# A change to a kernel

A Trainium2 kernel in raw Bass. Each change is traced through the code before it is run; then its result is given, and at the end why.

## The inputs

From the reference program:

~~~python
D_MODEL = 1024
BATCH = 1
SEQ = 1024
DEPTH = 1
MIX_WIDTH = D_MODEL
ATTN_WIDTH = MIX_WIDTH // 2
RET_WIDTH = MIX_WIDTH - ATTN_WIDTH
HEAD_DIM = 64
N_Q_HEADS = ATTN_WIDTH // HEAD_DIM
N_KV_HEADS = 2
GQA_GROUP = N_Q_HEADS // N_KV_HEADS
WINDOW = 128
BLOCK = 128
RET_HEADS = 4
RET_DK = RET_WIDTH // RET_HEADS
RET_DV = RET_WIDTH // RET_HEADS
CHUNK = 128
D_FF = 4 * D_MODEL
EPS = 1e-6
NEG_INF = -1e30
IN_SPLITS = (ATTN_WIDTH, N_KV_HEADS * HEAD_DIM, N_KV_HEADS * HEAD_DIM, RET_HEADS * RET_DK, RET_HEADS * RET_DK, RET_HEADS * RET_DV, RET_WIDTH)
IN_WIDTH = ATTN_WIDTH + 2 * N_KV_HEADS * HEAD_DIM + 2 * RET_HEADS * RET_DK + RET_HEADS * RET_DV + RET_WIDTH
kernel_name = 'hybrid_swa_sink_retention_adaln_block'
_drawn_inputs = setup_inputs
def setup_inputs(seed: int = 0) -> dict:
    key = jax.random.key(seed)
    ks = jax.random.split(key, 14)
    f32 = jnp.float32
    def normal(k, shape, scale):
        return jax.random.normal(k, shape, f32) * scale
    return {
        'x': normal(ks[0], (BATCH, SEQ, D_MODEL), 1.0),
        'c': normal(ks[1], (BATCH, D_MODEL), 1.0),
        'norm1_g': 1.0 + normal(ks[2], (DEPTH, D_MODEL), 0.05),
        'norm2_g': 1.0 + normal(ks[3], (DEPTH, D_MODEL), 0.05),
        'w_ada': normal(ks[4], (DEPTH, D_MODEL, 6 * D_MODEL), 0.5 * D_MODEL ** -0.5),
        'b_ada': normal(ks[5], (DEPTH, 6 * D_MODEL), 0.02),
        'w_in': normal(ks[6], (DEPTH, D_MODEL, IN_WIDTH), D_MODEL ** -0.5),
        'q_norm_g': 1.0 + normal(ks[7], (DEPTH, HEAD_DIM), 0.05),
        'k_norm_g': 1.0 + normal(ks[8], (DEPTH, HEAD_DIM), 0.05),
        'sinks': normal(ks[9], (DEPTH, N_Q_HEADS), 0.5),
        'ret_norm_g': 1.0 + normal(ks[10], (DEPTH, RET_WIDTH), 0.05),
        'w_out': normal(ks[11], (DEPTH, MIX_WIDTH, D_MODEL), MIX_WIDTH ** -0.5),
        'w_mlp1': normal(ks[12], (DEPTH, D_MODEL, D_FF), D_MODEL ** -0.5),
        'w_mlp2': normal(ks[13], (DEPTH, D_FF, D_MODEL), D_FF ** -0.5),
    }
def setup_inputs(seed=0):
    import zlib
    import numpy as np
    out = dict(_drawn_inputs(seed))
    spreads = {}
    factors = {'norm1_g': 3.787,
     'q_norm_g': 8.0,
     'k_norm_g': 8.0,
     'sinks': 200.0,
     'ret_norm_g': 7.364,
     'norm2_g': 8.0}
    for name, (base, spread) in spreads.items():
        noise = np.random.default_rng([zlib.crc32(name.encode()), seed]).standard_normal(out[name].shape)
        drawn = base * np.exp(spread * noise) if base else spread * noise
        out[name] = __import__('jax').numpy.asarray(drawn.astype(out[name].dtype))
    for name, factor in factors.items():
        out[name] = (out[name] * factor).astype(out[name].dtype)
    return out
~~~

## The kernel

This version passes the check below. Parts that the changes do not touch are left out, as marked.

~~~python
from contextlib import ExitStack
import concourse.bass as bass
from concourse import mybir
F32 = mybir.dt.float32
F32R = mybir.dt.float32r
ALU = mybir.AluOpType
ACT = mybir.ActivationFunctionType
AX_X = mybir.AxisListType.X
P = 128
D = 1024
S = 1024
KT = D // P
NB = S // P
HALF = 512
HEAD = 64
NQ, NKV = 8, 2
GQA = NQ // NKV
RH = 4
FF = 4 * D
EPS = 1e-6
IN_W = 2816
TK, TV, TQ, RQ, RK, RG, RV = 0, 1, 2, 6, 10, 14, 18
N_PROJ = IN_W // P
N_OUT = D // P
# ... lines 25 to 27 left out
T_A = N_PROJ
# ... lines 29 to 33 left out
C_ID, C_ONE, C_BLK, C_DIST, C_DEC, C_QDEC, C_KDEC = 0, 128, 256, 384, 640, 1152, 1664
C_CHUNK = 1668
C_W = 1672
V_C, V_BADA, V_N1, V_N2, V_RET, V_QG, V_KG, V_ROWS = 0, 8, 56, 64, 72, 76, 77, 78
# ... lines 38 to 54 left out
def hybrid_layer(nc, x, c, norm1_g, norm2_g, w_ada, b_ada, w_in, q_norm_g, k_norm_g, sinks,
                 ret_norm_g, w_out, w_mlp1, w_mlp2, consts, x_spill, out):
    ctx = ExitStack()
    with ctx:
        KB = 1024
        BASE = 16512
        ACTS, REG, WTS, TMP = BASE, BASE + 64 * KB, BASE + 160 * KB, BASE + 184 * KB
        def at(name, shape, off, dt=F32):
            return nc.alloc_sbuf_tensor_at(name, [P] + shape, dt, offset=off)
# ... lines 64 to 69 left out
        hid_lo = at("hid_lo", [KT, S], REG + 64 * KB, F32R)
        w_raw = at("w_raw", [2, KT, P], WTS)
        w_hi = at("w_hi", [2, KT, P], WTS + 8 * KB, F32R)
        w_lo = at("w_lo", [2, KT, P], WTS + 16 * KB, F32R)
        cst = at("cst", [C_W], TMP)
        small = {}
        o = TMP + C_W * 4
        for name, *shape in (("vec", V_ROWS), ("ct", KT), ("ada", 6 * KT), ("a1", KT), ("a2", KT), ("qg8", 1), ("eps", 1),
                             ("ss", NB), ("sd8", NB), ("rs8", NB), ("sink", NQ), ("nsink", NQ),
                             ("mx", 2, 4), ("nm", 2, 4), ("es", 2, 4), ("ex", 2, 4), ("den", 2, 4), ("rd", 2, 4),
                             ("bn", RH, 6), ("mv", RH, 2), ("rsd", RH), ("rri", RH), ("nmr", RH)):
            small[name] = at(name, list(shape), o)
            o += (shape[0] * (shape[1] if len(shape) > 1 else 1) * 4 + 31) // 32 * 32
        vec, ct, ada, a1, a2, qg8, eps, ss, sd8, rs8, sink, nsink = (
            small[k] for k in ("vec", "ct", "ada", "a1", "a2", "qg8", "eps", "ss", "sd8", "rs8", "sink", "nsink"))
# ... lines 85 to 87 left out
        assert TMPB + 16 * KB <= 229368, TMPB + 16 * KB - 229368
        xin = at("xin", [XS, D], REG)
        xt = at("xt", [KT, S], REG + 44 * KB)
        acc = at("acc", [4 * D], REG + 80 * KB)
        wada1 = [at(f"wada1_{k}", [2 * D], off) for k, off in enumerate(
            [REG + (4 * XS + 8 * i) * KB for i in range(3)] + [REG + 88 * KB] + [ACTS + 8 * i * KB for i in range(4)])]
        wada2 = at("wada2", [2, D], REG)
        diag = at("diag", [NB, P], TMPB)
        sqj = at("sqj", [2, D], TMPB + 4 * KB)
        vrow = at("vrow", [P], TMPB + 12 * KB)
        sqb = at("sqb", [2, HALF], TMPB)
        sdq = at("sdq", [2, HALF], TMPB + 4 * KB)
        riq = at("riq", [2, HALF], TMPB + 8 * KB)
        pr = [at("pr0", [GQA, 2 * P], TMPB), at("pr1", [GQA, 2 * P], TMPB + 4 * KB)]
        prt = at("prt", [2, GQA * P], TMPB + 8 * KB)
        vnat = at("vnat", [NB, P], TMPB + 12 * KB)
# ... lines 104 to 109 stand in the diff
        rvl = at("rvl", [RH, P], TMPB + 14 * KB)
        wo_hi = at("wo_hi", [N_OUT, HK, P], REG + 32 * KB, F32R)
        wo_lo = at("wo_lo", [N_OUT, HK, P], REG + 48 * KB, F32R)
        sq2 = at("sq2", [2, HALF], REG + 80 * KB)
        sqa = at("sqa", [2, HALF], REG + 84 * KB)
        sd2 = at("sd2", [2, HALF], REG + 88 * KB)
        rinv2 = at("rinv2", [2, HALF], REG + 92 * KB)
        ht2 = at("ht2", [2, HALF], REG + 64 * KB)
        rel = at("rel", [S], TMPB)
        rsq = at("rsq", [S], TMPB + 4 * KB)
        fin = at("fin", [S], TMPB + 8 * KB)
        ost = [at("ost0", [NB, P], TMPB + 12 * KB), at("ost1", [NB, P], TMPB)]
        ps = ctx.enter_context(nc.psum_tensor("ps", [P, 8, HALF], F32))
        ident = cst[:, C_ID:C_ID + P]
        ones = cst[:, C_ONE:C_ONE + P]
        blk = cst[:, C_BLK:C_BLK + P]
        dist = cst[:, C_DIST:C_DIST + 2 * P]
        HALVES = [slice(0, HALF), slice(HALF, S)]
        def flat(ap):
            return ap.rearrange("p a b -> p (a b)")
        def bank_pair(slot):
            return flat(ps[:, 2 * slot:2 * slot + 2, :])
        def tile_of(tensor, m):
            return flat(tensor[:, bass.ds(m, 1), :])
        def tokens(n):
            return slice(n * P, (n + 1) * P)
        def sem(name):
            return ctx.enter_context(nc.semaphore(name))
        s_cst, s_vrow, s_sink = sem("consts_loaded"), sem("vectors_loaded"), sem("sinks_loaded")
        s_c, s_id = sem("c_loaded"), sem("identity_loaded")
        s_xin = [sem(f"x_loaded_{n}") for n in range(NB)]
        s_wada1 = [sem(f"w_ada1_loaded_{k}") for k in range(KT + 1)]
        s_wada2 = [sem(f"w_ada2_loaded_{i}") for i in range(2)]
        s_raw = [sem("raw_loaded_0"), sem("raw_loaded_1")]
        s_spill, s_out = sem("x_spilled"), [sem("out_stored_0"), sem("out_stored_1")]
        s_last = sem("last_tile_stored")
        s_back = [sem(f"x_back_{m}") for m in range(KT)]
# ... lines 147 to 153 stand in the diff
        s_hn, s_v1, s_hi1, s_act1, s_act1p = (sem("x_over_rms"), sem("modulated"), sem("modulated_hi"),
                                              sem("modulated_lo_by_vector"), sem("modulated_lo_by_pool"))
        s_dve = sem("vector_step")
        s_sqb, s_qss, s_sdq, s_riq, s_qn = (sem("qk_squares"), sem("qk_sums"), sem("qk_sd"), sem("qk_rms_inverse"),
                                            sem("qk_normed"))
        s_gate, s_last0 = sem("ret_gate_ready"), sem("last_proj_first_half_done")
        s_vtr, s_vn = sem("v_transposed"), sem("v_natural")
        s_sc, s_add, s_nm, s_exp, s_pn = (sem("scores_done"), sem("scores_biased"), sem("neg_max_ready"),
                                          sem("exp_done"), sem("probs_ready"))
        s_pt, s_pe, s_pv, s_ao = (sem("probs_transposed"), sem("probs_t_ready"), sem("attention_done"),
                                  sem("attention_stored"))
        s_ahi, s_amix = sem("attention_hi"), sem("attention_split")
        s_rt, s_rvn, s_kdn = sem("ret_kv_transposed"), sem("ret_v_natural"), sem("ret_k_natural")
        s_in, s_inn, s_qd = sem("inner_done"), sem("inner_decayed"), sem("q_decayed")
        s_o, s_kv, s_st = sem("ret_out_done"), sem("ret_kv_done"), sem("state_ready")
        s_var, s_rsd, s_nmr, s_on = sem("ret_var"), sem("ret_sd"), sem("ret_norm_terms"), sem("ret_normed")
        s_ot, s_rvl, s_rhi, s_rmix = sem("ret_transposed"), sem("ret_gated"), sem("ret_hi"), sem("ret_split")
        s_sq2, s_sqa, s_ss2, s_sd2 = sem("x1_squares"), sem("x1_squares_summed"), sem("x1_sums"), sem("x1_sd")
        s_h2, s_hi2, s_act2 = sem("normed2"), sem("normed2_hi"), sem("normed2_split")
        s_rsq, s_hih, s_hid = sem("relu_squared"), sem("hidden_hi"), sem("hidden_ready")
        s_half, s_ftr, s_ost = sem("last_half_done"), sem("final_transposed"), sem("out_staged")
        out_t = out[0].rearrange("(b p) n -> p b n", p=P)
        block = ctx.enter_context(nc.Block())
        def wait(eng, s, v):
            if not isinstance(v, int) or v > 0:
                eng.wait_ge(s, v)
        def wait_used(eng, t, mlp=False):
            if mlp or (isinstance(t, int) and t >= T_M):
                eng.wait_ge(s_mmm, t - (T_M - 1))
            elif t >= T_A:
                eng.wait_ge(s_mma, 3 if t == T_A else 2 * min(t - T_A + 1, N_OUT))
# ... lines 185 to 198 left out
        NU = NB * NKV
# ... lines 200 to 207 left out
        def _(sp):
            sp.dma_start(vrow[V_C:V_C + KT, :], c.rearrange("b (t p) -> (b t) p", p=P)).then_inc(s_c, 16)
            sp.dma_start(cst[:, 0:C_ONE], consts[:, 0:C_ONE]).then_inc(s_id, 16)
# ... lines 211 to 230 left out
            for t in range(T_M):
                wait(sp, s_wlo, t - 1)
                if TQ <= t < TQ + GQA:
                    for g in range(NKV):
                        col = (t - TQ) * HEAD
                        sp.dma_start(w_raw[:, t % 2, :, g * HEAD:(g + 1) * HEAD],
                                     w_in_q[:, :, g, col:col + HEAD]).then_inc(s_raw[t % 2], 16)
                elif t < N_PROJ:
                    col = NQ * HEAD + t * P if t < TQ else (t + RH) * P if RG <= t < RV else (
                        t - RH) * P if t >= RV else t * P
                    load(t % 2, w_in_k[:, :, col:col + P])
                elif t < T_B:
                    for g in range(NKV):
                        sp.dma_start(w_raw[g * HEAD:(g + 1) * HEAD, t % 2, 0:HK, :],
                                     w_out_q[g][:, :, tokens(t - T_A)]).then_inc(s_raw[t % 2], 16)
                else:
                    load(t % 2, w_out_r[:, :, tokens(t - T_B)], HK)
                if t == 1:
                    sp.dma_start(cst[:, C_ONE:], consts[:, C_ONE:]).then_inc(s_cst, 16)
            for q in range(QUARTERS):
                for first, src in ((T_M + q * 2 * KT, w1_k[:, :, q * D:(q + 1) * D]),
                                   (T_M + (q * 2 + 1) * KT, w2_k[:, q, :, :])):
                    with sp.Fori(0, KT // 2) as i:
                        for s in range(2):
                            sp.wait_ge(s_wlo, i * 2 + (first + s - 1))
                            load(s, src[:, :, bass.ds(i * 2 * P + s * P, P)])
            for half in range(2):
                sp.wait_ge(s_ost, KT + half)
                blocks = slice(half * NB // 2, (half + 1) * NB // 2)
                sp.dma_start(out_t[:, blocks, tokens(KT - 1)], ost[1][:, blocks, :]).then_inc(s_last, 16)
            sp.wait_ge(s_last, 32)
        @block.gpsimd
        def _(pool):
            pool.dma_start(vrow[V_BADA:V_BADA + 48, :], b_ada.rearrange("l (t p) -> (l t) p", p=P)).then_inc(s_vrow, 16)
            pool.dma_start(vrow[V_N1:V_N1 + KT, :], norm1_g.rearrange("l (t p) -> (l t) p", p=P)).then_inc(s_vrow, 16)
            pool.dma_start(vrow[V_N2:V_N2 + KT, :], norm2_g.rearrange("l (t p) -> (l t) p", p=P)).then_inc(s_vrow, 16)
            pool.dma_start(vrow[V_RET:V_RET + RH, :], ret_norm_g.rearrange("l (t p) -> (l t) p", p=P)).then_inc(s_vrow, 16)
            for row, g in ((V_QG, q_norm_g), (V_KG, k_norm_g)):
# ... lines 269 to 274 stand in the diff
                                   ALU.subtract).then_inc(s_wlo, 1)
            for u in range(3, 2 * KT, 4):
                half, k = divmod(u, KT)
                cols = HALVES[half]
# ... lines 279 to 302 left out
            pool.wait_ge(s_sc, NU)
            back(2)
            def q_decayed(n):
                wait(pool, s_o, n)
                pool.tensor_tensor(qd[:, :, :], proj[:, RQ:RQ + RH, tokens(n)],
# ... lines 308 to 318 stand in the diff
                for m in range(KT):
                    u = half * KT + m
                    pool.wait_ge(s_sq2, u + 1)
                    if m:
# ... lines 323 to 326 left out
            for m in range(KT - 1):
                pool.wait_ge(s_ost, m + 1)
                pool.dma_start(out_t[:, :, tokens(m)], ost[m % 2][:, :, :]).then_inc(s_out[m % 2], 16)
# ... lines 330 to 332 left out
        def _(pe):
            def passes(bank, wh, wl, hi, lo, first, last):
                pe.matmul(bank, wh, hi, start=first, stop=False)
                pe.matmul(bank, wh, lo, start=False, stop=False)
                return pe.matmul(bank, wl, hi, start=False, stop=last)
            def chain(bank, slot, hi, lo, cols, ks, koff=0, before=None, wh=w_hi, wl=w_lo):
                for k in range(ks):
                    if before is not None:
                        before(k)
                    mm = passes(bank, wh[:, slot, k, :], wl[:, slot, k, :], hi[:, koff + k, cols], lo[:, koff + k, cols],
                                k == 0, k == ks - 1)
                return mm
            pe.wait_ge(s_c, 16)
            pe.wait_ge(s_id, 16)
            pe.transpose(ps[:, 6, 0:KT], vrow[V_C:V_C + KT, :], cst[0:KT, C_ID:C_ID + KT]).then_inc(s_vt, 1)
            for n in range(NB + 1):
                if n < NB:
                    pe.wait_ge(s_xin[n], 16)
                    wait(pe, s_xt, n - 1)
# ... lines 352 to 354 left out
                if n:
                    pe.wait_ge(s_diag, n)
                    wait(pe, s_hn, n - 2)
                    if n == 2:
                        pe.wait_ge(s_ct, 1)
                    for k in range(KT):
                        mm = pe.matmul(ps[:, 4 + 2 * ((n - 1) % 2) + k // 4, tokens(k % 4)],
                                       xin[:, (n - 1) % XS, tokens(k)], diag[:, n - 1, :], start=True, stop=True)
                    mm.then_inc(s_hnp, 1)
            pe.wait_ge(s_vrow, 16 * 8)
            pe.wait_ge(s_hn, NB)
            pe.transpose(ps[:, 7, 0:V_ROWS], vrow[0:V_ROWS, :], cst[0:V_ROWS, C_ID:C_ID + V_ROWS]).then_inc(s_vt, 1)
# ... lines 367 to 375 left out
            def qk_sums(tile):
                i = 0 if tile == TK else tile - TQ + 1
                for half in range(2):
                    u = 2 * i + half
                    pe.wait_ge(s_sqb, u + 1)
                    wait(pe, s_sdq, u - 1)
                    pe.matmul(ps[:, 4 + half, :], blk, sqb[:, half, :], start=True, stop=True).then_inc(s_qss, 1)
            def turn_v():
                pe.wait_ge(s_evp, TV + 1)
# ... lines 385 to 387 left out
            def scores(u):
# ... lines 389 to 393 left out
                wait(pe, s_add, u)
                for p in range(GQA):
                    mm = pe.matmul(ps[:, 4 + p // 2, (p % 2) * 256 + lo:(p % 2) * 256 + 256],
                                   proj[rows, TQ + p, tokens(n)],
                                   proj[rows, TK, (n - 1) * P + lo:(n + 1) * P], start=True, stop=True)
                mm.then_inc(s_sc, 1)
            def probs_turn(u):
                blocks = (0, 1) if u >= NKV else (1,)
                pe.wait_ge(s_pn, u + 1)
                wait(pe, s_ao, u)
# ... lines 404 to 407 left out
                tr.then_inc(s_pt, 1)
            def attend(u):
# ... lines 410 to 413 left out
                for b in ((0, 1) if n else (1,)):
                    mm = pe.matmul(ps[g * HEAD:(g + 1) * HEAD, 6, :], vnat[:, n - 1 + b, g * HEAD:(g + 1) * HEAD],
                                   prt[:, b, :], start=(b == 0 or n == 0), stop=(b == 1))
                mm.then_inc(s_pv, 1)
            pe.wait_ge(s_wlo, 2)
# ... lines 419 to 437 left out
            for t in range(2, N_PROJ):
                slot, u = t % 2, t - T_ATT
                pe.wait_ge(s_wlo, t + 1)
                pe.wait_ge(s_evp, t - 1)
                for half in range(2):
                    def before(k):
# ... lines 444 to 447 left out
                        if (half, k) == (0, 4) and t in ADA_TURN:
# ... lines 449 to 451 left out
                            wait(pe, s_ao, u - 1)
# ... lines 453 to 455 left out
                    mm = chain(ps[:, 2 * slot + half, :], slot, act_hi, act_lo, HALVES[half], KT, 0, before)
                    if (t, half) == (N_PROJ - 1, 0):
                        mm.then_inc(s_last0, 1)
                mm.then_inc(s_mmp, 1)
# ... lines 460 to 463 left out
            def ret_in(n):
                wait(pe, s_kdn, n)
                wait(pe, s_rvn, n)
                for h in range(RH):
                    pe.transpose(ps[:, 2, tokens(h)], proj[:, RK + h, tokens(n)], ident)
                for h in range(RH):
                    tr = pe.transpose(ps[:, 3, tokens(h)], proj[:, RV + h, tokens(n)], ident)
                tr.then_inc(s_rt, 1)
                wait(pe, s_inn, n)
                if n == 0:
                    pe.wait_ge(s_add, NU)
                for h in range(RH):
# ... lines 476 to 495 stand in the diff
            def ret_turn(n):
                pe.wait_ge(s_on, n + 1)
                wait(pe, s_rvl, n)
                for h in range(RH):
                    tr = pe.transpose(ps[:, 7, tokens(h)], onr[:, h, :], ident)
                tr.then_inc(s_ot, 1)
            for i, (m, half) in enumerate(OUT_A):
                if half == 0 or i < 4:
                    pe.wait_ge(s_wlo, T_A + m + 1)
                if i == 0:
                    pe.wait_ge(s_evp, N_PROJ - 1)
                wait(pe, s_eva, i - 1)
                def before(k):
                    if m == 0:
                        pe.wait_ge(s_amix, half * HK + k + 1)
                chain(ps[:, i % 2, :], m % 2, act_hi, act_lo, HALVES[half], HK, 0, before).then_inc(s_mma, 1)
                if i == 0:
                    pe.wait_ge(s_evp, N_PROJ)
                    ret_in(0)
# ... lines 515 to 525 stand in the diff
            def x1_sums(half):
                pe.wait_ge(s_sqa, (half + 1) * KT)
                wait(pe, s_sd2, half)
                pe.matmul(ps[:, 4, :], ones, sqa[:, half, :], start=True, stop=True).then_inc(s_ss2, 1)
            for b in range(2 * N_OUT):
                half, m = divmod(b, N_OUT)
                if half == 0:
                    pe.wait_ge(s_wlo, T_B + m + 1)
                if b < 2:
                    pe.wait_ge(s_eva, 2 * N_OUT - 1 + b)
                elif b < 4:
                    pe.wait_ge(s_kdn if b == 2 else s_rvn, NB)
                wait(pe, s_evb, b - 3)
                if b == 0:
                    pe.wait_ge(s_rmix, NB // 2)
                if b == N_OUT:
                    pe.wait_ge(s_rmix, NB)
                def before(k):
                    if (b, k) == (N_OUT + 1, 1):
                        x1_sums(0)
                chain(ps[:, b % 4, :], m, act_hi, act_lo, HALVES[half], HK, HK, before, wo_hi, wo_lo).then_inc(s_mmb, 1)
                if b == 2:
                    ret_turn(NB - 1)
            def product(t, slot, hi, lo, before=None):
                pe.wait_ge(s_wlo, t + 1)
                pe.wait_ge(s_evm, t - (T_M + 1))
                for half in range(2):
                    mm = chain(ps[:, 2 * slot + half, :], slot, hi, lo, HALVES[half], KT, 0,
                               (lambda k: before(half, k)) if before else None)
                mm.then_inc(s_mmm, 1)
            for half in range(2):
                for s in range(2):
# ... lines 558 to 562 left out
                    if half == 0:
                        pe.wait_ge(s_wlo, T_M + s + 1)
                        if s == 0:
                            pe.wait_ge(s_evb, 2 * N_OUT - 3)
                    if (half, s) == (0, 1):
                        pe.wait_ge(s_evb, 2 * N_OUT)
                    mm = chain(ps[:, 2 * s + half, :], s, act_hi, act_lo, HALVES[half], KT, 0, before)
                    if half == 1:
                        mm.then_inc(s_mmm, 1)
# ... lines 572 to 583 left out
            def turn(m, halves=(0, 1), evacuated=0):
                pe.wait_ge(s_evm, m + (N_TILES - KT - T_M + 1 + evacuated))
                wait(pe, s_ost, m)
# ... lines 587 to 597 left out
            pe.wait_ge(s_wlo, N_TILES)
# ... lines 599 to 608 left out
        def _(act):
            def split_hi(t, slot, count, mlp=False):
                ks = k_tiles(t)
                act.wait_ge(s_raw[slot], count)
                if isinstance(t, int) and T_B <= t < T_M:
                    act.activation(wo_hi[:, t - T_B, :, :], w_raw[:, slot, 0:ks, :], ACT.Copy).then_inc(s_whi, 1)
                    return
                wait_used(act, t - 2, mlp)
                act.activation(w_hi[:, slot, 0:ks, :], w_raw[:, slot, 0:ks, :], ACT.Copy).then_inc(s_whi, 1)
            def split_next(t):
                split_hi(t + 1, (t + 1) % 2, loaded(t + 1))
            act.wait_ge(s_vt, 1)
            act.activation(ct[:, :], ps[:, 6, 0:KT], ACT.Silu).then_inc(s_ct, 1)
            act.wait_ge(s_dve, 1)
            for n in range(NB + 1):
                if n < NB:
                    act.wait_ge(s_xin[n], 16)
                    wait(act, s_ssq, n - 1)
# ... lines 627 to 629 left out
                    act.activation(sd8[:, n:n + 1], ss[:, n:n + 1], ACT.Sqrt, bias=eps[:, :], scale=1.0 / D).then_inc(s_sd, 1)
                    act.wait_ge(s_xtp, n + 1)
                    act.activation(xt[:, :, tokens(n)], bank_pair(n % 2).rearrange("p (k n) -> p k n", k=KT),
                                   ACT.Copy).then_inc(s_xt, 1)
                if n:
# ... lines 635 to 640 stand in the diff
                half, k = divmod(u, KT)
                act.wait_ge(s_v1, u + 1)
                act.activation(act_hi[:, k, HALVES[half]], hn[:, k, HALVES[half]], ACT.Copy).then_inc(s_hi1, 1)
            def qk_sd(tile):
                i = 0 if tile == TK else tile - TQ + 1
                for half in range(2):
                    u = 2 * i + half
                    act.wait_ge(s_qss, u + 1)
                    wait(act, s_riq, u - 1)
                    act.activation(sdq[:, half, :], ps[:, 4 + half, :], ACT.Sqrt, bias=eps[:, :],
                                   scale=1.0 / HEAD).then_inc(s_sdq, 1)
            def exps(u):
                i, lo = u % 2, 0 if u >= NKV else P
                act.wait_ge(s_nm, u + 1)
                for p in range(GQA):
                    act.activation(pr[i][:, p, lo:], pr[i][:, p, lo:], ACT.Exp, bias=nm[:, i, p:p + 1],
                                   accum_out=den[:, i, p:p + 1])
                act.activation(ex[:, i, :], es[:, i, :], ACT.Exp).then_inc(s_exp, 1)
            def probs_copy(u):
                b0 = 0 if u >= NKV else 1
                act.wait_ge(s_pt, u + 1)
                wait(act, s_pv, u)
                act.activation(prt[:, b0:, :], ps[:, 6 + b0:8, :], ACT.Copy).then_inc(s_pe, 1)
            def attn_store(u):
                n, g = divmod(u, NKV)
                rows = slice(g * HEAD, (g + 1) * HEAD)
                act.wait_ge(s_pv, u + 1)
                act.activation(proj[rows, TQ:TQ + GQA, tokens(n)], ps[rows, 6, :].rearrange("p (k n) -> p k n", k=GQA),
                               ACT.Copy).then_inc(s_ao, 1)
            def attn_hi(half):
                for k in range(HK):
                    act.wait_ge(s_ao, (half + 1) * NU // 2)
                    act.activation(act_hi[:, k, HALVES[half]], proj[:, TQ + k, HALVES[half]], ACT.Copy).then_inc(s_ahi, 1)
            for t in range(N_PROJ):
# ... lines 675 to 683 stand in the diff
                    act.activation(flat(vnat[:, :, :]), flat(ps[:, 6:8, :]), ACT.Copy).then_inc(s_vn, 1)
                if u >= 1:
                    probs_copy(u - 1)
                if t == 9:
# ... lines 688 to 690 left out
                if t == N_PROJ - 1:
# ... lines 692 to 694 left out
                act.activation(proj[:, t, :], bank_pair(t % 2), ACT.Silu if RG <= t < RV else ACT.Copy).then_inc(s_evp, 1)
                if t < T_ATT and t != TV:
                    i = 0 if t == TK else t - TQ + 1
                    wait(act, s_qss, 2 * i)
                    act.wait_ge(s_evp, t + 1)
                    for half in range(2):
# ... lines 701 to 711 stand in the diff
                act.activation(act_hi[:, HK:, tokens(n)], rvl[:, :, :], ACT.Copy).then_inc(s_rhi, 1)
            def ret_norm(n):
                act.wait_ge(s_var, n + 1)
                act.activation(rsd[:, :], mv[:, :, 1], ACT.Sqrt, bias=eps[:, :]).then_inc(s_rsd, 1)
                act.wait_ge(s_nmr, n + 1)
                wait(act, s_ot, n)
                for h in range(RH):
                    on = act.activation(onr[:, h, :], ps[:, 5, tokens(h)], ACT.Identity,
# ... lines 720 to 730 stand in the diff
                if n < NB:
# ... lines 732 to 738 stand in the diff
                    split_next(T_A + n)
            unit = [0]
            def norm2_sd(half):
                act.wait_ge(s_ss2, half + 1)
                act.activation(sd2[:, half, :], ps[:, 4, :], ACT.Sqrt, bias=eps[:, :], scale=1.0 / D).then_inc(s_sd2, 1)
            def norm2_hi():
                half, k = divmod(unit[0], KT)
                act.wait_ge(s_h2, unit[0] + 1)
                act.activation(act_hi[:, k, HALVES[half]], ht2[:, unit[0] % 2, :], ACT.Identity,
                               bias=ada[:, 3 * KT + k:3 * KT + k + 1]).then_inc(s_hi2, 1)
# ... lines 749 to 755 stand in the diff
                act.wait_ge(s_evb, b + 1)
                wait(act, s_sqa, b - 1)
                act.activation(sq2[:, b % 2, :], x1t[:, m, HALVES[half]], ACT.Square).then_inc(s_sq2, 1)
                if b == N_OUT + 1:
# ... lines 760 to 771 left out
            def relu_split(t, slot, m, q):
                act.wait_ge(s_mmm, t - (T_M - 1))
                wait(act, s_rsq, m + q * KT)
                act.activation(rel[:, :], bank_pair(slot), ACT.Relu).then_inc(s_evm, 1)
                act.wait_ge(s_rsq, m + (q * KT + 1))
                act.activation(tile_of(hid_hi, m), rsq[:, :], ACT.Copy).then_inc(s_hih, 1)
# ... lines 778 to 789 left out
            def stage(m, slot):
# ... lines 791 to 793 left out
                act.activation(flat(ost[slot][:, :, :]), flat(ps[:, 4:6, :]), ACT.Copy).then_inc(s_ost, 1)
# ... lines 795 to 800 left out
            for half in range(2):
# ... lines 802 to 804 left out
                act.activation(flat(ost[1][:, half * NB // 2:(half + 1) * NB // 2, :]), ps[:, 4 + half, :],
                               ACT.Copy).then_inc(s_ost, 1)
        @block.vector
        def _(dve):
            own = [0]
            def link(ins):
                own[0] += 1
                ins.then_inc(s_dve, 1)
                dve.wait_ge(s_dve, own[0])
            def split_lo(t, slot):
                ks = k_tiles(t)
                dve.wait_ge(s_whi, t + 1)
                if isinstance(t, int) and T_B <= t < T_M:
                    m = t - T_B
                    dve.tensor_tensor(wo_lo[:, m, :, :], w_raw[:, slot, 0:ks, :], wo_hi[:, m, :, :].bitcast(F32),
                                      ALU.subtract).then_inc(s_wlo, 1)
                    return
                dve.tensor_tensor(w_lo[:, slot, 0:ks, :], w_raw[:, slot, 0:ks, :], w_hi[:, slot, 0:ks, :].bitcast(F32),
                                  ALU.subtract).then_inc(s_wlo, 1)
            def split_next(t):
                split_lo(t + 1, (t + 1) % 2)
            link(dve.memset(eps[:, :], EPS))
            def ada_step(j, k, row, s_row, u):
                dve.wait_ge(s_row, u)
                if k == 0:
                    dve.tensor_scalar(j, row, ct[:, 0:1], None, ALU.mult).then_inc(s_acc, 1)
                else:
                    dve.scalar_tensor_tensor(out=j, in0=row, scalar=ct[:, k:k + 1], in1=j,
                                             op0=ALU.mult, op1=ALU.add).then_inc(s_acc, 1)
            def rms_diag(n):
                dve.wait_ge(s_sd, n + 1)
                link(dve.reciprocal(rs8[:, n:n + 1], sd8[:, n:n + 1]))
                dve.tensor_scalar(diag[:, n, :], ident, rs8[:, n:n + 1], None, ALU.mult).then_inc(s_diag, 1)
            dve.wait_ge(s_id, 16)
            dve.wait_ge(s_ct, 1)
            for k in range(KT):
                for n in range(2 * k, min(2 * k + 2, NB)):
                    rms_diag(n)
                wait(dve, s_acc, k)
                if k < KT - 1:
                    ada_step(acc[:, 0:2 * D], k, wada1[k][:, :], s_wada1[k], 16)
# ... lines 846 to 857 stand in the diff
                dve.tensor_reduce(dst, ps[:, bank:bank + 2, :].rearrange("p b (m r) -> p (b m) r", r=P), AX_X,
                                  ALU.add).then_inc(s_adar, 1)
                dve.wait_ge(s_adar, turned)
                bias = vec[:, V_BADA + j * KT:V_BADA + (j + 1) * KT]
                if j in (1, 4):
                    gain, a = (V_N1, a1) if j == 1 else (V_N2, a2)
                    link(dve.scalar_tensor_tensor(out=dst, in0=dst, scalar=1.0, in1=bias, op0=ALU.add, op1=ALU.add))
# ... lines 865 to 870 stand in the diff
                half, k = divmod(u, KT)
                if u % 4 == 3:
                    return
                dve.wait_ge(s_hi1, u + 1)
# ... lines 875 to 877 left out
            for u in range(2 * KT):
                half, k = divmod(u, KT)
                dve.tensor_scalar(hn[:, k, HALVES[half]], hn[:, k, HALVES[half]], a1[:, k:k + 1], ada[:, k:k + 1],
                                  ALU.mult, ALU.add).then_inc(s_v1, 1)
# ... lines 882 to 884 left out
            def qk_norm(tile):
                i = 0 if tile == TK else tile - TQ + 1
                gain = vec[:, V_KG:V_KG + 1] if tile == TK else qg8[:, 0:1]
                for half in range(2):
                    u = 2 * i + half
                    dve.wait_ge(s_sdq, u + 1)
                    wait(dve, s_qn, u - 1)
                    dve.reciprocal(riq[:, half, :], sdq[:, half, :]).then_inc(s_riq, 1)
                    dve.wait_ge(s_riq, u + 1)
                    dve.scalar_tensor_tensor(out=proj[:, tile, HALVES[half]], in0=proj[:, tile, HALVES[half]], scalar=gain,
                                             in1=riq[:, half, :], op0=ALU.mult, op1=ALU.mult).then_inc(s_qn, 1)
            def bias_max(u):
                g, i, lo = u % NKV, u % 2, 0 if u >= NKV else P
                dve.wait_ge(s_sc, u + 1)
                wait(dve, s_pt, u - 1)
                for p in range(GQA):
                    ad = dve.scalar_tensor_tensor(
                        out=pr[i][:, p, lo:], in0=dist[:, lo:], scalar=-SLOPES[g * GQA + p],
                        in1=ps[:, 4 + p // 2, (p % 2) * 256 + lo:(p % 2) * 256 + 256], op0=ALU.mult, op1=ALU.add)
                ad.then_inc(s_add, 1)
                dve.wait_ge(s_add, u + 1)
                link(dve.tensor_reduce(mx[:, i, :], pr[i][:, :, lo:], AX_X, ALU.max))
                heads = slice(g * GQA, (g + 1) * GQA)
                link(dve.scalar_tensor_tensor(out=nm[:, i, :], in0=mx[:, i, :], scalar=-1.0, in1=nsink[:, heads],
                                              op0=ALU.mult, op1=ALU.min))
                dve.tensor_tensor(es[:, i, :], nm[:, i, :], sink[:, heads], ALU.add).then_inc(s_nm, 1)
            def normalise(u):
                i, lo = u % 2, 0 if u >= NKV else P
                dve.wait_ge(s_exp, u + 1)
                link(dve.tensor_tensor(den[:, i, :], den[:, i, :], ex[:, i, :], ALU.add))
                link(dve.reciprocal(rd[:, i, :], den[:, i, :]))
                for p in range(GQA):
                    pn = dve.tensor_scalar(pr[i][:, p, lo:], pr[i][:, p, lo:], rd[:, i, p:p + 1], None, ALU.mult)
# ... lines 918 to 927 left out
            for t in range(N_PROJ):
                u = t - T_ATT
                a = ADA_OPS * (t - 1)
                if 0 <= a < 4 * KT:
# ... lines 932 to 941 stand in the diff
                    ada_vector(j, 6, j + 1)
                if 0 <= a < 4 * KT:
                    ada_step2(a + 1)
                if t == N_PROJ - 1:
                    attn_lo(0)
                if u >= 0:
# ... lines 948 to 960 stand in the diff
                wait(dve, s_o, n)
                new, old = st[(n + 1) % 2], st[n % 2]
                if n == 0:
                    dve.tensor_copy(flat(new[:, :, :]), ps[:, 6, :]).then_inc(s_st, 1)
                    return
                dve.wait_ge(s_st, n)
                for h in range(RH):
                    sn = dve.scalar_tensor_tensor(out=new[:, h, :], in0=old[:, h, :],
                                                  scalar=cst[:, C_CHUNK + h:C_CHUNK + h + 1],
                                                  in1=ps[:, 6, tokens(h)], op0=ALU.mult, op1=ALU.add)
                sn.then_inc(s_st, 1)
            def ret_stats(n):
                dve.wait_ge(s_o, n + 1)
                for h in range(RH):
                    b = dve.bn_stats(bn[:, h, :], ps[:, 5, tokens(h)])
                link(b)
                wait(dve, s_on, n)
                for h in range(RH):
                    b = dve.bn_aggr(mv[:, h, :], bn[:, h, :])
                b.then_inc(s_var, 1)
            def ret_terms(n):
                dve.wait_ge(s_rsd, n + 1)
                dve.wait_ge(s_var, n + 1)
                link(dve.reciprocal(rri[:, :], rsd[:, :]))
                dve.scalar_tensor_tensor(out=nmr[:, :], in0=mv[:, :, 0], scalar=-1.0, in1=rri[:, :],
                                         op0=ALU.mult, op1=ALU.mult).then_inc(s_nmr, 1)
            def ret_gate(n):
                dve.wait_ge(s_ot, n + 1)
                wait(dve, s_rmix, n)
                dve.tensor_tensor(rvl[:, :, :], ps[:, 7, :].rearrange("p (h n) -> p h n", h=RH),
                                  proj[:, RG:RG + RH, tokens(n)], ALU.mult).then_inc(s_rvl, 1)
            def ret_lo(n):
                dve.wait_ge(s_rhi, n + 1)
                dve.tensor_tensor(act_lo[:, HK:, tokens(n)], rvl[:, :, :], act_hi[:, HK:, tokens(n)].bitcast(F32),
                                  ALU.subtract).then_inc(s_rmix, 1)
            def add_a(i):
                m, half = OUT_A[i]
                if half == 0:
                    dve.wait_ge(s_back[m], 16)
                dve.wait_ge(s_mma, i + 1)
# ... lines 1001 to 1016 stand in the diff
                if n < NB:
                    ret_state(n - 1)
                ret_stats(n - 1)
                if n < NB:
                    ret_k(n)
                ret_terms(n - 1)
                if n < NB:
                    ret_inner(n)
                if n >= 2:
                    ret_lo(n - 2)
                if n == 1:
                    dve.wait_ge(s_evp, RG + RH)
                    for h in range(RH):
                        dve.tensor_scalar(proj[:, RG + h, :], proj[:, RG + h, :], vec[:, V_RET + h:V_RET + h + 1],
                                          None, ALU.mult).then_inc(s_gate, 1)
                    dve.wait_ge(s_gate, RH)
                    split_next(T_A + n)
                if n < NB:
                    add_a(2 * n)
                if n == N_OUT - 1:
                    split_next(T_A + n)
                if n < NB:
                    add_a(2 * n + 1)
# ... lines 1040 to 1047 left out
            def norm2_unit():
                u = unit[0]
                half, k = divmod(u, KT)
                if k == 0:
                    dve.wait_ge(s_sd2, half + 1)
                    link(dve.reciprocal(rinv2[:, half, :], sd2[:, half, :]))
                wait(dve, s_act2, u - 1)
                dve.scalar_tensor_tensor(out=ht2[:, u % 2, :], in0=x1t[:, k, HALVES[half]], scalar=a2[:, k:k + 1],
                                         in1=rinv2[:, half, :], op0=ALU.mult, op1=ALU.mult).then_inc(s_h2, 1)
                if k:
                    norm2_lo(u - 1)
# ... lines 1059 to 1065 stand in the diff
                                         scalar=ada[:, 2 * KT + m:2 * KT + m + 1], in1=x1t[:, m, HALVES[half]],
                                         op0=ALU.mult, op1=ALU.add).then_inc(s_evb, 1)
                if b == 2:
                    ret_gate(NB - 1)
                    ret_lo(NB - 1)
# ... lines 1071 to 1076 left out
            def square_split(t, m, q):
                dve.wait_ge(s_evm, t - (T_M - 1))
                wait(dve, s_hid, m + q * KT)
                dve.tensor_tensor(rsq[:, :], rel[:, :], rel[:, :], ALU.mult).then_inc(s_rsq, 1)
# ... lines 1081 to 1089 left out
            def down(q):
                t1 = T_M + (q * 2 + 1) * KT
                def step(t, slot, count):
# ... lines 1093 to 1096 left out
                    if q == QUARTERS - 1:
                        wait(dve, s_ftr, m)
                    dve.scalar_tensor_tensor(out=tile_of(x1t, m) if q < QUARTERS - 1 else fin[:, :], in0=bank_pair(slot),
                                             scalar=ada[:, bass.ds(m + 5 * KT, 1)], in1=tile_of(x1t, m),
                                             op0=ALU.mult, op1=ALU.add).then_inc(s_evm, 1)
# ... lines 1102 to 1118 left out
            for half in range(2):
                dve.wait_ge(s_half, half + 1)
                dve.scalar_tensor_tensor(out=fin[:, HALVES[half]], in0=ps[:, 2 + half, :],
                                         scalar=ada[:, 6 * KT - 1:6 * KT], in1=x1t[:, KT - 1, HALVES[half]],
                                         op0=ALU.mult, op1=ALU.add).then_inc(s_evm, 1)
# ... lines 1124 to 1142 left out
~~~

## The check

Each version is built for the chip and then run in the instruction-level simulator with its race detector on. The run must end, and the outputs must be finite and agree with the reference within bounds. A version can fail by a data race, a semaphore race, a deadlock, NaN or inf, wrong values, a read of memory that it has not written, or a refusal by the build. The simulator fills memory that was never written with NaN and refuses most reads of bytes that still belong to an earlier tile.

## Change 1, to the kernel above

~~~diff
--- before.py
+++ after.py
@@ -104,6 +104,7 @@
         kdn = at("kdn", [RH, P], TMPB)
         rvn = at("rvn", [RH, P], TMPB + 2 * KB)
         inn = at("inn", [RH, P], TMPB + 4 * KB)
+        inn0 = at("inn0", [RH, P], ACTS + 62 * KB)
         qd = at("qd", [RH, P], TMPB + 6 * KB)
         st = [at(f"st{i}", [RH, P], TMPB + (8 + 2 * i) * KB) for i in range(2)]
         onr = at("onr", [RH, P], TMPB + 12 * KB)
@@ -147,7 +148,7 @@
         s_whi, s_wlo = sem("w_hi_ready"), sem("w_lo_ready")
         s_mmp, s_mma, s_mmb, s_mmm = (sem(n) for n in ("proj_done", "out_a_done", "out_b_done", "mlp_done"))
         s_evp, s_eva, s_evb, s_evm = (sem(n) for n in ("proj_stored", "out_a_added", "out_b_added", "mlp_evacuated"))
-        s_vt, s_ct = sem("vec_transposed"), sem("c_act_ready")
+        s_vt, s_vec, s_ct = sem("vectors_transposed"), sem("vectors_ready"), sem("c_act_ready")
         s_xtp, s_xt, s_ssq, s_sd = sem("x_transposed"), sem("xt_ready"), sem("x_squares"), sem("x_sd")
         s_diag, s_hnp = sem("diag_ready"), sem("x_scaled_transposed")
         s_acc, s_adat, s_adar, s_ada = (sem("ada_partial_done"), sem("ada_turned"), sem("ada_banks_read"), sem("ada_ready"))
@@ -269,6 +270,10 @@
                 for half in range(2):
                     pool.dma_start(vrow[row:row + 1, half * HEAD:(half + 1) * HEAD], g).then_inc(s_vrow, 16)
             pool.dma_start(sink[:, :], sinks[0].partition_broadcast(P)).then_inc(s_sink, 16)
+            pool.wait_ge(s_vec, 1)
+            pool.tensor_scalar(qg8[:, :], vec[:, V_QG:V_QG + 1], HEAD ** -0.5, None, ALU.mult).then_inc(s_vec, 1)
+            pool.wait_ge(s_sink, 16)
+            pool.tensor_scalar(nsink[:, :], sink[:, :], -1.0, None, ALU.mult).then_inc(s_vec, 1)
             for t in range(2):
                 pool.wait_ge(s_whi, t + 1)
                 pool.tensor_tensor(w_lo[:, t, :, :], w_raw[:, t, :, :], w_hi[:, t, :, :].bitcast(F32),
@@ -308,11 +313,10 @@
                                    cst[:, C_QDEC:C_QDEC + RH * P].rearrange("p (h n) -> p h n", h=RH),
                                    ALU.mult).then_inc(s_qd, 1)
             pool.wait_ge(s_evp, RQ + RH)
-            pool.wait_ge(s_pt, NU)
-            q_decayed(0)
             for m in range(4, KT):
                 pool.wait_ge(s_amix, HK + m - 3)
                 back(m)
+            pool.wait_ge(s_pt, NU)
             for n in range(1, NB):
                 q_decayed(n)
             for half in range(2):
@@ -476,20 +480,23 @@
                     mm = pe.matmul(ps[:, 4, tokens(h)], proj[:, RK + h, tokens(n)], proj[:, RQ + h, tokens(n)],
                                    start=True, stop=True)
                 mm.then_inc(s_in, 1)
-            def ret_out(n):
+            def ret_kv(n):
                 pe.wait_ge(s_kdn, n + 1)
                 pe.wait_ge(s_rvn, n + 1)
                 wait(pe, s_st, n)
-                if n + 1 < NB:
-                    for h in range(RH):
-                        mm = pe.matmul(ps[:, 6, tokens(h)], kdn[:, h, :], rvn[:, h, :], start=True, stop=True)
-                    mm.then_inc(s_kv, 1)
+                for h in range(RH):
+                    mm = pe.matmul(ps[:, 6, tokens(h)], kdn[:, h, :], rvn[:, h, :], start=True, stop=True)
+                mm.then_inc(s_kv, 1)
+            def ret_out(n):
+                pe.wait_ge(s_rvn, n + 1)
                 pe.wait_ge(s_inn, n + 1)
-                pe.wait_ge(s_qd, n + 1)
+                if n:
+                    pe.wait_ge(s_qd, n)
+                    pe.wait_ge(s_st, n)
                 wait(pe, s_on, n)
                 for h in range(RH):
                     bank = ps[:, 5, tokens(h)]
-                    mm = pe.matmul(bank, inn[:, h, :], rvn[:, h, :], start=True, stop=(n == 0))
+                    mm = pe.matmul(bank, (inn if n else inn0)[:, h, :], rvn[:, h, :], start=True, stop=(n == 0))
                     if n:
                         mm = pe.matmul(bank, qd[:, h, :], st[n % 2][:, h, :], start=False, stop=True)
                 mm.then_inc(s_o, 1)
@@ -515,11 +522,16 @@
                 elif i % 2:
                     n = (i + 1) // 2
                     if n == 1:
+                        ret_out(0)
                         probs_turn(NU - 1)
+                        ret_in(1)
                         attend(NU - 1)
                         pe.wait_ge(s_ao, NU)
-                    if n >= 2:
-                        ret_turn(n - 2)
+                        ret_kv(0)
+                        continue
+                    ret_turn(n - 2)
+                    if n < NB:
+                        ret_kv(n - 1)
                     ret_out(n - 1)
                     if n < NB:
                         ret_in(n)
@@ -635,6 +647,8 @@
                     act.wait_ge(s_hnp, n)
                     act.activation(hn[:, :, tokens(n - 1)],
                                    bank_pair(2 + (n - 1) % 2).rearrange("p (k n) -> p k n", k=KT), ACT.Copy).then_inc(s_hn, 1)
+            act.wait_ge(s_vt, 2)
+            act.activation(vec[:, :], ps[:, 7, 0:V_ROWS], ACT.Copy).then_inc(s_vec, 1)
             split_next(-1)
             split_next(0)
             for u in range(2 * KT):
@@ -675,9 +689,11 @@
                 u = t - T_ATT
                 if u >= 1:
                     exps(u - 1)
+                if 0 < t < 4:
+                    split_next(t)
                 if 0 < t <= T_ATT and t - 1 != TV:
                     qk_sd(t - 1)
-                if t:
+                if t >= 4:
                     split_next(t)
                 if t == TV + 2:
                     act.wait_ge(s_vtr, 1)
@@ -701,11 +717,10 @@
                         act.activation(sqb[:, half, :], proj[:, t, HALVES[half]], ACT.Square).then_inc(s_sqb, 1)
                 if u >= 1:
                     attn_store(u - 1)
-            exps(NU - 1)
-            split_next(T_A)
             def ret_v(n):
                 act.wait_ge(s_rt, n + 1)
                 wait(act, s_o, n)
+                wait(act, s_kv, n)
                 act.activation(flat(rvn[:, :, :]), ps[:, 3, :], ACT.Copy).then_inc(s_rvn, 1)
             def ret_hi(n):
                 act.wait_ge(s_rvl, n + 1)
@@ -720,11 +735,13 @@
                                         bias=nmr[:, h:h + 1], scale=rri[:, h:h + 1])
                 on.then_inc(s_on, 1)
             ret_v(0)
+            exps(NU - 1)
+            split_next(T_A)
             probs_copy(NU - 1)
             attn_store(NU - 1)
             attn_hi(1)
             for n in range(1, NB + 1):
-                if 1 < n < N_OUT - 1:
+                if 1 < n < N_OUT - 1 or n == NB:
                     split_next(T_A + n)
                 if n >= 2:
                     ret_hi(n - 2)
@@ -732,7 +749,7 @@
                     ret_v(n)
                 if n == N_OUT - 1:
                     act.wait_ge(s_in, NB)
-                    act.wait_ge(s_qd, NB)
+                    act.wait_ge(s_qd, NB - 1)
                     split_next(T_A + n)
                 ret_norm(n - 1)
                 if n == 1:
@@ -749,7 +766,7 @@
                 unit[0] += 1
             for b in range(2 * N_OUT):
                 half, m = divmod(b, N_OUT)
-                if b <= N_OUT:
+                if 1 <= b <= N_OUT:
                     split_next(T_B + b)
                 if b == 2:
                     ret_hi(NB - 1)
@@ -846,12 +863,6 @@
                 else:
                     ada_step(acc[:, D:2 * D], k, wada1[k][:, D:2 * D], s_wada1[k], 16)
                     ada_step(acc[:, 0:D], k, wada1[k][:, 0:D], s_wada1[k + 1], 16)
-                if k == KT - 3:
-                    dve.wait_ge(s_vt, 2)
-                    link(dve.tensor_copy(vec[:, :], ps[:, 7, 0:V_ROWS]))
-                    link(dve.tensor_scalar(qg8[:, :], vec[:, V_QG:V_QG + 1], HEAD ** -0.5, None, ALU.mult))
-                    dve.wait_ge(s_sink, 16)
-                    link(dve.tensor_scalar(nsink[:, :], sink[:, :], -1.0, None, ALU.mult))
             def ada_vector(j, bank, turned):
                 dst = ada[:, j * KT:(j + 1) * KT]
                 dve.wait_ge(s_adat, turned)
@@ -865,6 +876,7 @@
                     link(dve.tensor_tensor(a[:, :], dst, vec[:, gain:gain + KT], ALU.mult))
                 else:
                     link(dve.tensor_tensor(dst, dst, bias, ALU.add))
+            dve.wait_ge(s_vec, 3)
             ada_vector(1, 2, 1)
             ada_vector(0, 0, 2)
             def low1(u):
@@ -932,10 +944,12 @@
                     ada_step2(a)
                 if u >= 1:
                     normalise(u - 1)
+                if 0 < t < 4:
+                    dve.wait_ge(s_wlo, 2)
+                    split_next(t)
                 if 0 < t <= T_ATT and t - 1 != TV:
                     qk_norm(t - 1)
-                if t:
-                    dve.wait_ge(s_wlo, 2)
+                if t >= 4:
                     split_next(t)
                 if t in ADA_TURN:
                     j = 2 + ADA_TURN[t]
@@ -948,13 +962,17 @@
                     bias_max(u)
             def ret_k(n):
                 dve.wait_ge(s_rt, n + 1)
-                wait(dve, s_o, n)
+                wait(dve, s_kv, n)
                 kdec = cst[:, C_KDEC:C_KDEC + RH].unsqueeze(2).broadcast_to([P, RH, P])
                 dve.tensor_tensor(kdn[:, :, :], ps[:, 2, :].rearrange("p (h n) -> p h n", h=RH), kdec,
                                   ALU.mult).then_inc(s_kdn, 1)
             def ret_inner(n):
                 dve.wait_ge(s_in, n + 1)
-                dve.tensor_tensor(flat(inn[:, :, :]), ps[:, 4, :], cst[:, C_DEC:C_DEC + RH * P],
+                if n:
+                    wait(dve, s_o, n)
+                if n == 1:
+                    dve.wait_ge(s_pt, NU)
+                dve.tensor_tensor(flat((inn if n else inn0)[:, :, :]), ps[:, 4, :], cst[:, C_DEC:C_DEC + RH * P],
                                   ALU.mult).then_inc(s_inn, 1)
             def ret_state(n):
                 dve.wait_ge(s_kv, n + 1)
@@ -1001,16 +1019,16 @@
                 dve.scalar_tensor_tensor(out=x1t[:, m, HALVES[half]], in0=ps[:, i % 2, :],
                                          scalar=ada[:, 2 * KT + m:2 * KT + m + 1], in1=x1t[:, m, HALVES[half]],
                                          op0=ALU.mult, op1=ALU.add).then_inc(s_eva, 1)
+            dve.wait_ge(s_evp, N_PROJ)
+            ret_k(0)
+            ret_inner(0)
             normalise(NU - 1)
+            add_a(0)
             split_next(T_A)
-            add_a(0)
-            ret_k(0)
             add_a(1)
-            dve.wait_ge(s_pt, NU)
-            ret_inner(0)
             attn_lo(1)
             for n in range(1, NB + 1):
-                if 1 < n < N_OUT - 1:
+                if 1 < n < N_OUT - 1 or n == NB:
                     split_next(T_A + n)
                 if n >= 2:
                     ret_gate(n - 2)
@@ -1059,7 +1077,7 @@
                 unit[0] += 1
             for b in range(2 * N_OUT):
                 half, m = divmod(b, N_OUT)
-                if b <= N_OUT:
+                if 1 <= b <= N_OUT:
                     split_next(T_B + b)
                 dve.wait_ge(s_mmb, b + 1)
                 dve.scalar_tensor_tensor(out=x1t[:, m, HALVES[half]], in0=ps[:, b % 4, :],
~~~

### Trace

1. The diff in order.
- `inn0`: new [4,128] F32 alias, 2 KB at ACTS+62 KB.
- `s_vec`: new semaphore.
- Pool: waits `s_vec` 1, writes `qg8` and `nsink`.
- Pool tail: `q_decayed(0)` dropped, `s_pt` wait moved behind `back(4..7)`.
- PE: `ret_out` split into `ret_kv` (bank 6) and `ret_out` (bank 5); new order at i=1.
- ACT: `vec` copied from bank 7; for t=1..3 the split precedes `qk_sd`; `ret_v` gains an `s_kv` wait; `ret_v(0)` precedes `exps(15)`; `s_qd` limit becomes 7; the T_B+1 split moves to n=8.
- DVE: vec block removed, `s_vec` 3 wait added; splits reordered; `ret_k` waits `s_kv`; `ret_inner` gets new waits; prologue reordered; T_B+1 split moved.

2. `vec`, `qg8`, `nsink`. PE transposes into bank 7 after `pe.wait_ge(s_vrow, 16 * 8)` (four row DMAs plus four half-rows make eight) and `s_hn` 8, raising `s_vt` to 2. ACT waits `s_vt` 2, copies, and raises `s_vec` to 1. Pool waits 1, then adds two, and DVE waits 3. Could the wait at 1 be met by Pool? No, both Pool increments follow it in program order. The value 3 needs all three. `sink` is covered by `pool.wait_ge(s_sink, 16)`. Both Pool operations use SBUF operands and an immediate, so no PSUM operand reaches Pool. All printed DVE reads of these three come after the `s_vec` 3 wait.

3. Can that wait block Pool too early? Pool's eight vector DMAs and the sink DMA are issued before it. ACT reaches the copy without the Pool splits, since `split_next(-1)` comes later. Is bank 7 rewritten while ACT reads? Later projection tiles wait `s_evp` at least 1, which ACT raises after the copy. Lines 367 to 375 are left out; DVE reads those turned results at banks 2 and 0, not 7. The removed DVE block's `link` calls are self-counted by `own`, and the printed outside wait on `s_dve` is for 1.

4. Early splits, t=1..3. ACT at t=1 splits tile 2 and needs tile 0's matmuls done; it evacuated tile 0 at t=0. At t=3 it splits tile 4 and needs tile 2, evacuated at t=2. So no new dependency on `qk_sums`. DVE waits `s_whi` 3, 4, 5, all raised before that trip's `qk_sd`. DVE waits `s_wlo` 2 before its first increment, so Pool's 1 and 2 stay unambiguous; t>=4 follows from that.

5. Prologue, with NU=16. `ret_in(0)` comes after `s_evp` 22 and writes banks 2, 3 and 4. Bank 4 has `s_add` 16. DVE then runs `ret_k(0)` on `kdn` (TMPB 0-2 KB) and ACT runs `ret_v(0)` on `rvn` (2-4 KB), while unit 15 is still unnormalised. Does unit 15 live there? `pr[15%2]` is `pr1`, 4-8 KB. `pr0` belonged to unit 14. ACT's `probs_copy(14)` stands in loop trip t=21 behind `s_pt` 15, before the tile-21 evacuation that raises `s_evp` to 22. PE waits that 22 before `ret_in(0)`. Thus pr0's readers are done at `s_rt` 1.

6. `inn0`. It cannot use 4-8 KB, and lies at ACTS+62 KB. The lines placing `act_hi` and `act_lo` are left out; two 32 KB [8,1024] tensors filling ACTS would put 62-64 KB at k=7, tokens 512-1023, of one of them. Does the projection still read it? `ret_inner(0)` waits `s_in` 1, incremented by a PE matmul after every projection matmul; the Trainium skill's TensorE page states that MATMULs complete in program order. Out-A chains read k 0-3 only. The next writer of k=7 there is block 4's `ret_hi` or `ret_lo`, long after both engines are past `s_o` 1, hence after `ret_out(0)` has read `inn0`.

7. PE at i=1. The printed `OUT_A` uses leave its table unseen; `if half == 0 or i < 4` and the `wait_used` value 3 fit m=0,1,0,1. The chain wants `s_wlo` T_A+2. DVE gets there through `ret_k(0)`, `ret_inner(0)`, `normalise(15)`, `add_a(0)`, `split_next(T_A)`. `normalise(15)` needs `s_exp` 16, which ACT gives after `ret_v(0)`. `add_a(0)` needs `s_mma` 1, from i=0. None needs i=1, so no cycle.

8. Then `ret_out(0)` waits `s_rvn` 1 and `s_inn` 1 and writes bank 5, free since `s_add` 16. `probs_turn(15)` waits `s_pn` 16 and `s_ao` 15, already raised. `ret_in(1)` waits `s_kdn` 1, `s_rvn` 1, then `s_inn` 1 before bank 4. `attend(15)` follows `probs_copy(15)`. `s_ao` 16 frees bank 6 for `ret_kv(0)`, and `s_kv` becomes 1. ACT order is `exps`, `split_next(T_A)`, `probs_copy`, `attn_store`, each fed by an earlier PE step.

9. State memory. st1 occupies 10-12 KB, inside `prt`. `ret_state(0)` waits `s_kv` 1, and the PE matmul that raises it follows `attend(15)`, prt's last reader. `inn` and `qd` lie on `pr1`; `ret_inner(1)` waits `s_pt` 16, and Pool waits `s_pt` 16 before `q_decayed(1)`. `onr` lies on `vnat`; ACT has passed `s_pv` 16.

10. Reuse at n=1: `kdn` waits `s_kv` 1; `rvn` waits both `s_o` 1 and `s_kv` 1, its two readers; `inn` waits `s_o` 1. Middle trip n=4: `ret_kv(3)` wants `s_kdn` 4, `s_rvn` 4, `s_st` 3 (bank 6 read by `ret_state(2)`); `ret_out(3)` wants `s_qd` 3, `s_st` 3, `s_on` 3. `q_decayed(3)` is the third increment, so the shift by one agrees. `ret_state(3)` overwrites st0, last read on PE by `ret_out(2)`, after `s_o` 3.

11. Last trips. n=7: `ret_kv(6)` makes `s_kv` 7, matching waits up to 7 in `ret_k(7)` and `ret_v(7)`. n=8: no kv; `ret_out(7)` wants `s_qd` 7 and `s_st` 7, both reached. `s_kdn` and `s_rvn` reach 8 for the b=2,3 waits.

12. Pool tail. `back(4..7)` waits `s_amix` 5..8. DVE supplies these in `attn_lo(1)`, before anything that needs `s_qd`. So `q_decayed(1)` is not in a cycle with `ret_out(1)`. The destination offsets are in left-out lines, but scores have finished by `s_sc` 16 and the attention split of each tile by `s_amix`.

13. Weights. `wo_hi` overwrites REG+32 KB onward. ACT waits `s_in` 8 and `s_qd` 7 before its first tile, which covers PE and all seven Pool reads of RQ. The T_B+1 split occurs once, at n=8, since b now starts at 1. Its raw load waits `s_wlo` 30, reached at n=6. Both ACT and DVE have it first in trip 8, and ACT's needs nothing from DVE's trip 8.

14. Weighing. Counts, buffer reuse and queue orders close at every place examined. The riskiest new access is the early `kdn`/`rvn`/`inn0` writing, closed by `dve.wait_ge(s_rt, n + 1)`, `act.wait_ge(s_rt, n + 1)` and `dve.wait_ge(s_in, n + 1)`. The remaining doubt is in hidden placement lines. The forecast is a pass.

Verdict before the run: it passes the check (chance of passing: 85 in 100).

### Result

The version passed the check.

## Why change 1 passed

A near version deadlocked:

~~~text
DeadlockException: Deadlock detected!
simulate(): machine quiescent with 6 timeline(s) still parked — deadlock:
  The program has branches, so an instruction said to be still to come may never run.
  Core 0: ACT is stuck at I-5313 (EventSemaphore, just before kernel.py:626): q_decayed (Sem192) is 7 and must be >= 8. Everything found on this core that adds to it has run; PL I-595 (TensorTensor, kernel.py:312) is the last in program order.
  Core 0: PL is stuck at I-597 (TensorCopy, kernel.py:330): x1_squares (Sem204) is 0 and must be >= 1. ACT I-5336 (Activation, kernel.py:775) would add 1, but comes 16 instructions after I-5313, where ACT is stuck; 15 more instructions would add to it.
[cut]
~~~

From that version to this one:

~~~diff
--- before.py
+++ after.py
@@ -750,5 +750,5 @@
                 if n == N_OUT - 1:
                     act.wait_ge(s_in, NB)
-                    act.wait_ge(s_qd, NB)
+                    act.wait_ge(s_qd, NB - 1)
                     split_next(T_A + n)
                 ret_norm(n - 1)
~~~

The change removes one `q_decayed` call: Pool no longer runs `q_decayed(0)`, so `for n in range(1, NB)` gives seven increments of `s_qd`. Every waiter must count one less. On PE the wait became `pe.wait_ge(s_qd, n)` under `if n:`, which reaches 7 at block 7. On ACT, the guard before the first write of `wo_hi` became `act.wait_ge(s_qd, NB - 1)`, also 7. That limit still covers every Pool read of `proj[:, RQ:RQ + RH, ...]`, since the seventh increment belongs to the last call.

The near version differs only there, with `act.wait_ge(s_qd, NB)`. Its message says `q_decayed (Sem192) is 7 and must be >= 8` and that everything found that adds to it has run, Pool's I-595 being the last. ACT stays at I-5313. Pool has gone on and waits at I-597 for `x1_squares`, which ACT would raise only after I-5313, so Pool is a victim of the stuck ACT. The rule, a wait on a semaphore raised by 1 at a time, as `s_qd` is, needs as many increments as it names, comes from the code's counts and the message.

The block-0 product moved to `inn0`, and the matmul that reads `qd` in `ret_out` stands under `if n:`, so block 0 never reads `qd` and dropping the call loses no value.

On a chip. No chip run of this version is shown, and a pass in the simulator leaves that open.

The trace in hindsight. The forecast was right. Steps 10, 11 and 13 decided it: seven increments, PE's last wait at 7, ACT's limit at 7. Recounted, `range(1, 8)` gives seven calls and `q_decayed(3)` is the third increment, as stated. Step 7 has no false value, but it rested on a guess at the `OUT_A` table, which is left out. Step 6 guessed where `act_hi` and `act_lo` lie, and step 12 left the `back` destinations open; the pass settles for the simulator that these accesses are ordered there. Step 3 left the turned-result lines unseen. The trace listed the ACT limit among the checks but named the early scratch writes as the riskiest; the near run shows that the limit was a real way to break.

To carry over. When a change removes one trip of a loop that increments a semaphore, recount the total and compare it with every wait on that semaphore on every engine, including distant guards that use the full trip count as "all done".
